# A change to a kernel

A Trainium2 kernel in Tile. Each change is traced through the code before it is run; then its result is given, and at the end why.

## The inputs

From the reference program:

~~~python
D_MODEL = 1024
BATCH = 1
SEQ = 512
DEPTH = 1
N_HEADS = 16
HEAD_DIM = 64
N_KV = 4
HPG = N_HEADS // N_KV
ATTN_DIM = N_HEADS * HEAD_DIM
KV_DIM = N_KV * HEAD_DIM
CMP_BLOCK = 32
CMP_STRIDE = 16
CMP_HIDDEN = 256
SEL_BLOCK = 64
N_SEL = 16
WINDOW = 512
Q_BLOCK = 128
FORCE_BONUS = 1e4
LRU_WIDTH = 1024
LRU_BLOCKS = 16
LRU_BW = LRU_WIDTH // LRU_BLOCKS
CONV_W = 4
LRU_C = 8.0
D_FF = -(-8 * D_MODEL // 768) * 256
IN_DIM = ATTN_DIM + 6 * KV_DIM + 3 * N_HEADS + 2 * LRU_WIDTH + 2 * D_MODEL
EPS = 1e-6
DEPTH_2 = 2
CHUNK = 64
QBLK = 128
POOL_WIDTH = D_MODEL
POOL_GROUPS = 4
POOL_GROUP = POOL_WIDTH // POOL_GROUPS
POOL_WINDOWS = (2, 4, 8, 16)
DIFF_QK_DIM = 128
DIFF_V_DIM = 2 * DIFF_QK_DIM
DIFF_HEADS = D_MODEL // DIFF_V_DIM
DIFF_QK_WIDTH = DIFF_HEADS * 2 * DIFF_QK_DIM
DIFF_V_WIDTH = DIFF_HEADS * DIFF_V_DIM
ROT_DIM = DIFF_QK_DIM // 4
ROPE_THETA = 500000.0
N_BRANCHES = 2
IN_WIDTH = POOL_WIDTH + 2 * DIFF_QK_WIDTH + DIFF_V_WIDTH + N_BRANCHES * D_MODEL
def setup_inputs(seed=0):
    out = dict(first_inputs(seed))
    for name, value in second_inputs(seed + 1).items():
        if name != "x":
            out[name + "_2"] = value
    return out
def setup_inputs(seed=0):
    import zlib
    import numpy as np
    out = dict(_drawn_inputs(seed))
    spreads = {}
    factors = {'norm1_g': 4.325,
     'q_norm_g': 8.0,
     'k_norm_g': 8.0,
     'cmp_pos_k': 8.0,
     'cmp_b1_k': 8.0,
     'cmp_b2_k': 21.795,
     'cmp_b1_v': 23.353,
     'cmp_b2_v': 8.0,
     'lru_ba': 8.0,
     'lru_bi': 8.0,
     'norm2_g': 3.099,
     'norm1_g_2': 2.991,
     'q_norm_g_2': 7.037,
     'k_norm_g_2': 6.734,
     'lam_k1_2': 3.096,
     'subln_g_2': 35.154,
     'pool_scale_2': 5.596,
     'norm2_g_2': 3.45}
    for name, (base, spread) in spreads.items():
        noise = np.random.default_rng([zlib.crc32(name.encode()), seed]).standard_normal(out[name].shape)
        drawn = base * np.exp(spread * noise) if base else spread * noise
        out[name] = __import__('jax').numpy.asarray(drawn.astype(out[name].dtype))
    for name, factor in factors.items():
        out[name] = (out[name] * factor).astype(out[name].dtype)
    return out
~~~

## The kernel

This version passes the check below. Parts that the changes do not touch are left out, as marked.

~~~python
import math
from contextlib import ExitStack
import numpy as np
import concourse.bass as bass
import concourse.tile as tile
from concourse import mybir
from concourse.masks import make_identity
from concourse._compat import with_exitstack
F32 = mybir.dt.float32
F32R = mybir.dt.float32r
I32 = mybir.dt.int32
AF = mybir.ActivationFunctionType
OP = mybir.AluOpType
PSUM = bass.MemoryType.PSUM
DRAM = bass.MemoryType.DRAM
P = 128
T = 512
NT = T // P
D = 1024
KC = D // P
FF = 2816
FC = FF // P
EPS = 1e-6
BIG = 1e30
GELU_C = math.sqrt(2.0 / math.pi)
SLOPES = [float(s) for s in np.power(2.0, -8.0 * np.arange(1, 17) / 16).astype(np.float32)]
COLS = {}
ROWS = {}
def _layout(table, items):
    o = 0
    for name, n in items:
        table[name] = (o, n)
        o += n
    return o
NCOL = _layout(COLS, [
    ("g1", 8), ("g2", 8), ("cw", 32), ("cb", 8), ("ba", 8), ("bi", 8), ("lam", 8),
    ("posk", 16), ("posv", 16),
    ("g1_0", 8), ("g1_1", 8), ("g2_0", 8), ("g2_1", 8), ("sub_0", 2), ("sub_1", 2), ("ps_0", 8), ("ps_1", 8),
])
NROW = _layout(ROWS, [
    ("qg", 64), ("kg", 192), ("b2k", 64), ("b2v", 64),
    ("qg_0", 128), ("qg_1", 128), ("kg_0", 128), ("kg_1", 128),
])
POOL_W = (2, 4, 8, 16)
class Piece:
    def __init__(self, ap, n=1024, name=""):
        self.ap = ap
        self.name = name
        self.n = n
        self.f = self.H = self.L = None
class Prog:
    def __init__(self):
        self.steps = []
    def add(self, fn, pieces=()):
        self.steps.append((list(pieces), fn))
class HL:
    __slots__ = ("H", "L")
    def __init__(self, H, L):
        self.H = H
        self.L = L
@with_exitstack
def two_blocks(ctx: ExitStack, tc: tile.TileContext, I, out, dbg=None, upto=None, on_step=None):
    nc = tc.nc
    PE, ACT, DVE, POOL, SP = nc.tensor, nc.scalar, nc.vector, nc.gpsimd, nc.sync
    const = ctx.enter_context(tc.tile_pool(name="const", bufs=1))
    slots = ctx.enter_context(tc.tile_pool(name="slots", bufs=1))
    wpool = ctx.enter_context(tc.tile_pool(name="wpool", bufs=1))
    tmp = ctx.enter_context(tc.tile_pool(name="tmp", bufs=1))
    psum = ctx.enter_context(tc.tile_pool(name="psum", bufs=1, space=PSUM))
    dram = ctx.enter_context(tc.tile_pool(name="dram", bufs=1, space=DRAM))
    NS = 70
    uid = [0]
    def nm(s):
        uid[0] += 1
        return f"{s}{uid[0]}"
    def slot(dt=F32, n=512):
        return slots.tile([P, n], dt, tag="s" if n == 512 else "s2", name=nm("s"), bufs=NS if n == 512 else 1)
    def tp(shape, dt=F32, tag="tmp", bufs=2):
        return tmp.tile(shape, dt, tag=tag, name=nm(tag), bufs=bufs)
    def bank(tag, bufs, shape=(P, 512), dt=F32):
        return psum.tile(list(shape), dt, tag=tag, name=nm(tag), bufs=bufs)
    def gbank(shape=(P, 512)):
        return bank("g", 3, shape)
    def sbank(shape=(P, 512)):
        return bank("s", 2, shape)
    def tbank(shape=(P, 512)):
        return bank("t", 2, shape)
    def obank(shape=(P, 512)):
        return bank("o", 1, shape)
    def f32(ap):
        return ap.bitcast(F32)
    def mm(o, l, r, start, stop):
        PE.matmul(o, l, r, start=start, stop=stop, skip_group_check=True)
    def tt(o, a, b, op, eng=None):
        (eng or DVE).tensor_tensor(o, a, b, op)
    def stt(o, a, s, b, op0, op1):
        DVE.scalar_tensor_tensor(o, a, s, b, op0=op0, op1=op1)
    def ts(o, a, s1, op0, s2=None, op1=None):
        if op1 is None:
            DVE.tensor_scalar(o, a, s1, None, op0=op0)
        else:
            DVE.tensor_scalar(o, a, s1, s2, op0=op0, op1=op1)
    def act(o, a, f, **kw):
        ACT.activation(o, a, f, **kw)
    def rsqrt(o, v, n):
        t = tp([P, n], tag="rq", bufs=2)
        DVE.tensor_scalar(t.bitcast(I32), v.bitcast(I32), 1, None, op0=OP.logical_shift_right)
        DVE.tensor_scalar(o.bitcast(I32), t.bitcast(I32), -1.0, float(0x5F3759DF), op0=OP.mult, op1=OP.add)
        for _ in range(3):
            tt(t, o, o, OP.mult)
            stt(t, t, -0.5, v, OP.mult, OP.mult)
            stt(o, t, 1.5, o, OP.add, OP.mult)
    def split(o, src, eng=None):
        act(o.H, src, AF.Copy)
        tt(o.L, src, f32(o.H), OP.subtract, eng)
    def dump(name, ap):
        if dbg is not None and name in dbg:
            SP.dma_start(dbg[name], ap)
    cols = const.tile([P, NCOL], F32, name="cols")
    SP.dma_start(cols, I["cols"])
    rows = const.tile([P, NROW], F32, name="rows")
    def col(name, i=0):
        o, _ = COLS[name]
        return cols[:, o + i:o + i + 1]
    def row(name, a=0, n=None):
        o, m = ROWS[name]
        return rows[:, o + a:o + a + (n or m)]
    ident = const.tile([P, P], F32, name="ident")
    make_identity(nc, ident)
    ones = const.tile([P, P], F32, name="ones")
    POOL.memset(ones, 1.0)
    def load(name, shape):
        t = const.tile(list(shape), F32, name=name)
        SP.dma_start(t, I[name])
        return t
    WF, WH = 3, 3
    stream = []
    state = {"dma": 0, "split": 0, "cur": 0}
    def w_dma(upto_i):
        while state["dma"] < min(upto_i, len(stream)):
            p = stream[state["dma"]]
            p.f = wpool.tile([P, 1024], F32, tag="wf", name=nm("wf"), bufs=WF)
            SP.dma_start(p.f[:, :p.n], p.ap)
            state["dma"] += 1
    def w_split(upto_i, pool_l=False):
        while state["split"] < min(upto_i, len(stream)):
            i = state["split"]
            w_dma(i + 1)
            p = stream[i]
            h = wpool.tile([P, 1024], F32R, tag="wh", name=nm("wh"), bufs=WH)
            act(h[:, :p.n], p.f[:, :p.n], AF.Copy)
            l = wpool.tile([P, 1024], F32R, tag="wl", name=nm("wl"), bufs=WH)
            tt(l[:, :p.n], p.f[:, :p.n], f32(h)[:, :p.n], OP.subtract, POOL if pool_l else DVE)
            p.H, p.L = h, l
            state["split"] += 1
    prog = Prog()
    mode = {"pool_l": False}
    def emit():
        stream.clear()
        for pieces, _ in prog.steps:
            stream.extend(pieces)
        for n, (pieces, fn) in enumerate(prog.steps):
            if on_step:
                on_step(n, pieces[0].name if pieces else fn.__qualname__.split(".")[-1] if "lambda" not in fn.__qualname__ else
                        "L" + str(fn.__code__.co_firstlineno))
            if pieces:
                w_split(state["cur"] + len(pieces), mode["pool_l"])
                state["cur"] += len(pieces)
            fn()
            if pieces:
                for p in pieces:
                    p.f = p.H = p.L = None
                w_dma(state["cur"] + WF - 1)
                w_split(state["cur"] + 2, mode["pool_l"])
    def fm_blocks(ps, piece, blocks, first, last):
        n = len(blocks)
        for i, (b, x) in enumerate(blocks):
            c = slice(b * P, (b + 1) * P)
            mm(ps, piece.H[:, c], x.H, first and i == 0, False)
            mm(ps, piece.H[:, c], x.L, False, False)
            mm(ps, piece.L[:, c], x.H, False, last and i == n - 1)
    def fm_unit(piece, xs, evac):
        def fn():
            ps = gbank()
            fm_blocks(ps, piece, list(enumerate(xs)), True, True)
            evac(ps)
        prog.add(fn, [piece])
    def fm_pair(pa, pb, xs, ea, eb, between=None):
        def fn():
            x = list(enumerate(xs))
            a, b = gbank(), gbank()
            fm_blocks(a, pa, x[:-1], True, False)
            fm_blocks(b, pb, x[:-1], True, False)
            fm_blocks(a, pa, x[-1:], False, True)
            fm_blocks(b, pb, x[-1:], False, True)
            if between:
                between()
            ea(a)
            eb(b)
        prog.add(fn, [pa, pb])
    def tm_unit(p0, p1, xs, part, last=None):
        W = {}
        def half(h):
            def fn():
                if h == 0:
                    W[0], W[1] = (p0.H, p0.L), (p1.H, p1.L)
                ps = gbank((P, 2, 256))
                for k in range(KC):
                    wH, wL = W[k // 4]
                    x = xs[k]
                    w = slice((k % 4) * 256, (k % 4 + 1) * 256)
                    for e in range(2):
                        t = 2 * h + e
                        c = slice(t * P, (t + 1) * P)
                        mm(ps[:, e, :], x.H[:, c], wH[:, w], k == 0 and e == 0, False)
                        mm(ps[:, e, :], x.H[:, c], wL[:, w], False, False)
                        mm(ps[:, e, :], x.L[:, c], wH[:, w], False, k == KC - 1 and e == 1)
                part(h, ps)
                if h == 1:
                    W.clear()
                    if last:
                        last()
            return fn
        return [lambda: prog.add(half(0), [p0, p1]), lambda: prog.add(half(1))]
    class Norm:
        pass
    def norm_begin():
        n = Norm()
        n.acc = None
        n.count = 0
        return n
    def scaled(x, gain):
        o = HL(slot(F32R), slot(F32R))
        act(o.H, x, AF.Copy, scale=gain)
        stt(o.L, x, gain, f32(o.H), OP.mult, OP.subtract)
        return o
    def norm_tile(n, k, x, gain):
        o = scaled(x, gain)
        if n.acc is None:
            n.acc = slot()
            tt(n.acc, x, x, OP.mult, POOL)
        else:
            sq = slot()
            if k == KC - 1:
                act(sq, x, AF.Square)
                tt(n.acc, n.acc, sq, OP.add)
            else:
                tt(sq, x, x, OP.mult, POOL)
                tt(n.acc, n.acc, sq, OP.add, POOL)
        return o
    def tok_rstd(accs, width):
        ps = tbank()
        for t in range(NT):
            for i, a in enumerate(accs):
                mm(ps[:, t:t + 1], a[:, t * P:(t + 1) * P], ones[:, 0:1], i == 0, i == len(accs) - 1)
        v = tp([P, NT], tag="rv", bufs=2)
        ts(v, ps[:, :NT], 1.0 / width, OP.mult, EPS, OP.add)
        r = tp([P, NT], tag="rt", bufs=2)
        rsqrt(r, v, NT)
        return r
    def tok_bcast(r):
        ps = tbank()
        d = slot()
        for t in range(NT):
            c = slice(t * P, (t + 1) * P)
            ts(d[:, c], ident, r[:, t:t + 1], OP.mult)
            mm(ps[:, c], ones, d[:, c], True, True)
        o = slot()
        act(o, ps, AF.Copy)
        return o
    def norm_end(n):
        n.r = tok_rstd(n.acc if isinstance(n.acc, list) else [n.acc], D)
        n.bc = tok_bcast(n.r)
    def transpose(o, i):
        PE.transpose(o, i, ident)
    xs = [None] * KC
    X = [None] * KC
# ... lines 278 to 299 left out
    S = {}
    def consts_1():
        SP.dma_start(rows, I["rows"].to_broadcast([P, NROW]))
        S["kgq"] = const.tile([P, 3, 64], F32, name="kgq")
# ... lines 304 to 324 left out
        t = [const.tile([P, 8], F32, name=f"sp{i}") for i in range(7)]
# ... lines 326 to 339 left out
        S["A"] = const.tile([P, 8], F32, name="spA")
        ts(S["A"], t[6], -4.0, OP.mult)
        S["hA"] = const.tile([P, 8], F32, name="sphA")
        ts(S["hA"], t[6], -2.0, OP.mult)
        S["hba"] = const.tile([P, 16], F32, name="hba")
        ts(S["hba"], cols[:, COLS["ba"][0]:COLS["ba"][0] + 16], 0.5, OP.mult)
    def wsrc(name, i):
        return Piece(I[name][i], name=f"{name}{i}")
    KV = {"k": [None] * 4, "v": [None] * 4}
    def cmp_unit(c, j):
        def evac(ps):
            for g, lo in ((2 * j, 0), (2 * j + 1, 64)):
                a = slot()
                tt(a[lo:lo + 64, :], ps[lo:lo + 64, :], n1.bc[lo:lo + 64, :], OP.mult)
                if lo == 0:
                    act(a[64:128, 0:511], a[0:64, 1:512], AF.Copy)
                else:
                    act(a[0:64, 1:512], a[64:128, 0:511], AF.Copy)
                KV[c][g] = a
        return wsrc("wcmp", (0 if c == "k" else 2) + j), evac
    Z = {}
    def cmp_z(c):
        pos = cols[:, COLS["pos" + c][0]:COLS["pos" + c][0] + 16]
        zf = [slot() for _ in range(4)]
        for q in range(4):
            POOL.memset(zf[q].rearrange("p (l g n) -> p l g n", l=4, g=4)[:, :, :, 31:32], 0.0)
            for g in range(4):
# ... lines 367 to 371 left out
                tt(z, s, pos[:, 4 * q:4 * q + 4, None].to_broadcast([P, 4, 31]), OP.add, POOL)
        zz = []
        for q in range(4):
            o = HL(slot(F32R), slot(F32R))
            split(o, zf[q])
            zz.append(o)
        Z[c] = zz
        KV[c] = None
    def cmp_hidden(c):
        st = {}
        for q in range(4):
            pc = wsrc("w1" + c, q)
            def fn(q=q, pc=pc):
# ... lines 385 to 394 left out
                if q == 3:
                    x1 = tp([P, 256], tag="c1")
                    tt(x1, ps, S["b1"][:, 256 * "kv".index(c):256 * "kv".index(c) + 256], OP.add)
                    S["hid" + c] = gelu2(x1, 256, "cg")
                    Z[c] = None
            prog.add(fn, [pc])
    def gelu2(x, n, tag):
        u = tp([P, n], tag=tag + "u")
        act(u, x, AF.Square)
        stt(u, u, 1.0 / 0.044715, x, OP.add, OP.mult)
        act(u, u, AF.Tanh, scale=GELU_C * 0.044715)
        stt(u, u, 1.0, x, OP.add, OP.mult)
        return u
    def cmp_out_k():
        hid = S["hidk"]
        pt = tbank((P, 2, 2 * P))
        for c in range(2):
            transpose(pt[:, c, :P], hid[:, c * P:(c + 1) * P])
        ht = tp([P, 2, P], tag="ht")
        act(ht, pt[:, :, :P], AF.Copy, scale=0.5)
        ps = tbank()
        for c in range(2):
            mm(ps[:, :64], ht[:, c, :], S["w2k"][:, c, :], c == 0, c == 1)
        kc = tp([P, 64], tag="kc")
        tt(kc, ps[:, :64], row("b2k"), OP.add)
        sq = tp([P, 64], tag="kcs")
        tt(sq, kc, kc, OP.mult)
        v = tp([P, 1], tag="kcv")
        DVE.tensor_reduce(v, sq, axis=mybir.AxisListType.X, op=OP.add)
        ts(v, v, 1.0 / 64, OP.mult, EPS, OP.add)
        r = tp([P, 1], tag="kcr")
        rsqrt(r, v, 1)
        kd = tp([P, 2, 64], tag="kd")
        for d in range(2):
            stt(kd[:, d, :], kc, r, S["kgq"][:, 0, :], OP.mult, OP.mult)
        pt = tbank()
        transpose(pt[:, :P], kd.rearrange("p a b -> p (a b)"))
        S["kcT"] = HL(const.tile([P, P], F32R, name="kcH"), const.tile([P, P], F32R, name="kcL"))
        split(S["kcT"], pt[:, :P])
    def cmp_out_v():
# ... lines 435 to 449 left out
        S["vc"] = const.tile([P, 4, P], F32R, name="vc")
        act(S["vc"][:, :, 0:64], vf, AF.Copy)
        tt(S["vc"][:, :, 64:128], vf, f32(S["vc"])[:, :, 0:64], OP.subtract)
    def nsa_gates():
        wg = slot()[:, :384].rearrange("p (k c) -> p k c", k=KC)
        g = cols[:, COLS["g1"][0]:COLS["g1"][0] + 8]
        tt(wg, S["wgs"], g[:, :, None].to_broadcast([P, KC, 48]), OP.mult)
        ps = tbank((P, NT, P))
        for t in range(NT):
            for k in range(KC):
                mm(ps[:, t, :48], X[k][:, t * P:(t + 1) * P], wg[:, k, :], k == 0, k == KC - 1)
        hr = tp([P, NT], tag="hr", bufs=1)
        ts(hr, n1.r, 0.5, OP.mult)
        S["gate"] = const.tile([P, NT, 48], F32, name="gate")
        for t in range(NT):
            act(S["gate"][:, t, :], ps[:, t, :48], AF.Tanh, scale=hr[:, t:t + 1])
        ts(S["gate"], S["gate"], 0.5, OP.mult, 0.5, OP.add)
        for k in range(KC):
            X[k] = None
    LR = [dict() for _ in range(KC)]
    lru = [None] * KC
    m1d = [dram.tile([P, 512], F32, name=f"m1d{k}") for k in range(KC)]
    t3d = [dram.tile([P, 512], F32, name=f"t3d{k}") for k in range(KC)]
    def lru_x(k):
        def evac(ps):
            xb = slot()
            tt(xb, ps, n1.bc, OP.mult)
            xc = slot()
            cw = COLS["cw"][0] + 4 * k
            ts(xc, xb, cols[:, cw + 3:cw + 4], OP.mult, col("cb", k), OP.add)
            for j in range(3):
                d = 3 - j
                stt(xc[:, d:], xb[:, :T - d], cols[:, cw + j:cw + j + 1], xc[:, d:], OP.mult, OP.add)
            LR[k]["xc"] = xc
        return wsrc("wlx", k), evac
    def lru_g(k):
        def evac(ps):
            x = slot()
            tt(x, ps, n1.bc, OP.mult)
            g = slot()
            act(g, x, AF.Square)
            stt(g, g, 1.0 / 0.044715, x, OP.add, OP.mult)
            act(g, g, AF.Tanh, scale=GELU_C * 0.044715)
            stt(g, g, 1.0, x, OP.add, OP.mult)
            LR[k]["g"] = g
        return wsrc("wlg", k), evac
    def lru_ri(k):
        L = LR[k]
        xc = L["xc"]
        pr, pi = sbank(), sbank()
        mm(pr, S["bd"][0, k // 4][:, k % 4, :], xc, True, True)
        mm(pi, S["bd"][1, k // 4][:, k % 4, :], xc, True, True)
        t1 = slot()
        act(t1, pr, AF.Tanh, scale=0.5, bias=S["hba"][:, k:k + 1])
        t2 = slot()
        act(t2, pi, AF.Tanh, scale=0.5, bias=S["hba"][:, 8 + k:9 + k])
        stt(xc, t2, 1.0, xc, OP.add, OP.mult)
        v0 = slot()
        act(v0, t1, AF.Exp, scale=S["A"][:, k:k + 1], bias=S["A"][:, k:k + 1])
        th = slot()
        act(th, t1, AF.Tanh, scale=S["hA"][:, k:k + 1], bias=S["hA"][:, k:k + 1])
        ts(v0, v0, 0.5, OP.mult, 0.5, OP.add)
        p = slot()
        stt(p, th, 1.0, v0, OP.subtract, OP.mult)
        stt(v0, p, 2.0, v0, OP.add, OP.mult)
        a = slot()
        stt(a, th, 1.0, v0, OP.add, OP.mult)
        tt(xc, xc, v0, OP.mult, POOL)
        L["th"], L["a"] = th, a
    def lru_sqrt(ks):
        for k in ks:
            act(LR[k]["th"], LR[k]["th"], AF.Sqrt, scale=-1.0)
    def lru_scan(k):
        L = LR[k]
        tt(L["xc"], L["xc"], L["th"], OP.mult, POOL)
        h = slot()
        DVE.tensor_tensor_scan(h, L["a"], L["xc"], 0.0, op0=OP.mult, op1=OP.add)
        stt(h, h, 0.5, L["g"], OP.mult, OP.mult)
        if k == 0:
            dump("lru0", h)
        lru[k] = HL(slot(F32R), slot(F32R))
        split(lru[k], h)
        LR[k] = None
    mg1 = [None] * KC
    def gate_t(store, name, k):
        def evac(ps):
            z = slot()
            tt(z, ps, n1.bc, OP.mult)
            store[k] = slot()
            act(store[k], z, AF.Tanh, scale=0.5)
        return wsrc(name, k), evac
    def mg1_unit(k):
        piece, ev = gate_t(mg1, "wmg1", k)
        def evac(ps):
            ev(ps)
            SP.dma_start(t3d[k], mg1[k])
        return piece, evac
    def o_lru(k):
        def evac(ps):
            m = slot()
            SP.dma_start(m, t3d[k])
            stt(m, m, 1.0, ps, OP.add, OP.mult)
            SP.dma_start(m1d[k], m)
        return wsrc("wol", k), evac
    QT, KT, VT = {}, {}, {}
    def heads_norm(zs, n, width, hs=None):
        sq = tp([P, NT * n, width], tag="hsq", bufs=1)
        act(sq, zs, AF.Square)
        ss = tp([P, NT * n], tag="hss")
        DVE.tensor_reduce(ss, sq, axis=mybir.AxisListType.X, op=OP.add)
        ts(ss, ss, 1.0 / width, OP.mult, EPS, OP.add)
        r = tp([P, NT * n], tag="hr_")
        rsqrt(r, ss, NT * n)
        return r
    def tok_evac(nrm, shape):
        zz = []
        def part(h, ps):
            if h == 0:
                zz.append(tp([P, NT, *shape], tag="zs", bufs=1))
            for e in range(2):
                t = 2 * h + e
                act(zz[0][:, t].rearrange("p a b -> p (a b)"), ps[:, e, :], AF.Copy, scale=nrm.r[:, t:t + 1])
        return part, zz
    def q_unit(g):
        part, zz = tok_evac(n1, (4, 64))
        def evac():
            zs = zz.pop()
            z3 = zs.rearrange("p t h d -> p (t h) d")
            r = heads_norm(z3, 4, 64)
            rr = r.rearrange("p (t h) -> p t h", t=NT)
            tt(rr, rr, S["hs"][:, None, 4 * g:4 * g + 4].to_broadcast([P, NT, 4]), OP.mult)
            tt(z3, z3, r[:, :, None].to_broadcast([P, 16, 64]), OP.mult)
            S["zq", g] = zs
        def tail():
            zs = S.pop(("zq", g))
            for hp in range(2):
                pt = tbank()
                for t in range(NT):
                    transpose(pt[:, t * P:(t + 1) * P], zs[:, t, 2 * hp:2 * hp + 2, :].rearrange("p a b -> p (a b)"))
                for e in range(2):
                    q = slot(F32R)
                    lo = 64 * e
                    act(q[0:64, :], pt[lo:lo + 64, :], AF.Copy)
                    tt(q[64:128, :], pt[lo:lo + 64, :], f32(q)[0:64, :], OP.subtract)
                    QT[4 * g + 2 * hp + e] = q
        return [wsrc("wq", 2 * g), wsrc("wq", 2 * g + 1)], part, evac, tail
    def kv_unit(g):
        part, zz = tok_evac(n1, (4, 64))
        def evac():
            zs = zz.pop()
            sq = tp([P, NT, 2, 64], tag="hsq", bufs=1)
            act(sq, zs[:, :, 0:2, :], AF.Square)
            ss = tp([P, NT * 2], tag="hss")
            DVE.tensor_reduce(ss, sq.rearrange("p t c d -> p (t c) d"), axis=mybir.AxisListType.X, op=OP.add)
            ts(ss, ss, 1.0 / 64, OP.mult, EPS, OP.add)
            r = tp([P, NT, 2], tag="hr_")
            rsqrt(r.rearrange("p t c -> p (t c)"), ss, NT * 2)
            kd = tp([P, NT, 2, 2, 64], tag="hsq", bufs=1)
            for c in range(2):
                tt(zs[:, :, c, :], zs[:, :, c, :], r[:, :, c:c + 1].to_broadcast([P, NT, 64]), OP.mult)
                for d in range(2):
                    tt(kd[:, :, c, d, :], zs[:, :, c, :],
                       S["kgq"][:, c + 1:c + 2, :].to_broadcast([P, NT, 64]), OP.mult)
            S["kd", g] = kd
            vs = []
            for c in range(2):
                v = slot(F32R)
                vv = v.rearrange("p (t e d) -> p t e d", t=NT, e=2)
                act(vv[:, :, 0, :], zs[:, :, 2 + c, :], AF.Copy)
                tt(vv[:, :, 1, :], zs[:, :, 2 + c, :], f32(vv)[:, :, 0, :], OP.subtract)
                vs.append(v)
            VT[g] = vs
        def tail():
            kd = S.pop(("kd", g))
            ks = []
            for c in range(2):
                pt = tbank()
                for t in range(NT):
                    transpose(pt[:, t * P:(t + 1) * P], kd[:, t, c].rearrange("p a b -> p (a b)"))
                o = HL(slot(F32R), slot(F32R))
                split(o, pt)
                ks.append(o)
            KT[g] = ks
        return [wsrc("wkv", 2 * g), wsrc("wkv", 2 * g + 1)], part, evac, tail
    PC = {}
    def cmp_scores(g):
        ps = sbank((P, NT, 4, 32))
        for i in range(NT):
            for hl in range(4):
                q = QT[4 * g + hl][:, i * P:(i + 1) * P]
                mm(ps[:, i, hl, :], q, S["kcT"].H[:, 32 * g:32 * g + 32], True, False)
                mm(ps[:, i, hl, :], q, S["kcT"].L[:, 32 * g:32 * g + 32], False, True)
        s = slot().rearrange("p (i h n) -> p i h n", i=NT, h=4)
        for hl in range(4):
            tt(s[:, :, hl, :], ps[:, :, hl, :], S["Dc"], OP.add)
        tt(s, s, S["sl"][:, None, 4 * g:4 * g + 4, None].to_broadcast([P, NT, 4, 32]), OP.mult)
        m = tp([P, NT, 4], tag="cm")
        DVE.tensor_reduce(m, s, axis=mybir.AxisListType.X, op=OP.max)
        ts(m, m, -1e25, OP.max)
        tt(s, s, m[:, :, :, None].to_broadcast([P, NT, 4, 32]), OP.subtract)
        act(s, s, AF.Exp)
        c = tp([P, NT, 4], tag="cs")
        DVE.tensor_reduce(c, s, axis=mybir.AxisListType.X, op=OP.add)
        ts(c, c, 1e-30, OP.max)
        DVE.reciprocal(c, c)
        gt = S["gate"].rearrange("p t (h b) -> p t h b", b=3)[:, :, 4 * g:4 * g + 4, 0]
        tt(c, c, gt, OP.mult)
        tt(s, s, c[:, :, :, None].to_broadcast([P, NT, 4, 32]), OP.mult)
        PC[g] = s
    def cmp_probs(g):
        s = PC[g]
        pt = tbank()
        for i in range(NT):
            transpose(pt[:, i * P:(i + 1) * P], s[:, i].rearrange("p a b -> p (a b)"))
        o = HL(slot(F32R), slot(F32R))
        split(o, pt)
        PC[g] = o
    PR, PTT = {}, {}
    def pcols(pr, i, a=0, b=None):
        t, o = ((pr[1], 0), (pr[2], 0), (pr[1], 128), (pr[0], 0))[i]
        return t[:, o + a:o + ((i + 1) * P if b is None else b)]
    def sc_group(h, br, tiles):
        g = h // 4
        key = (h, br)
        if key not in PR:
            PR[key] = ([slot(), slot(), slot()], tp([P, NT], tag="pm", bufs=3), tp([P, NT], tag="psm", bufs=3))
        pr, mx, sm = PR[key]
        ps = sbank()
        o = 0
        where = []
        for i in tiles:
            n = (i + 1) * P
            n2 = max(n, 256)
            q = QT[h][:, i * P:(i + 1) * P]
            mm(ps[:, o:o + n2], q, KT[g][br].H[:, :n2], True, False)
            mm(ps[:, o:o + n2], q, KT[g][br].L[:, :n2], False, True)
            where.append((i, n, o))
            o += n
        for i, n, o in where:
# ... lines 689 to 694 left out
    def sc_scale(h, br):
        pr, mx, sm = PR[h, br]
        c = tp([P, NT], tag="pc", bufs=2)
        DVE.reciprocal(c, sm)
        gt = S["gate"].rearrange("p t (h b) -> p t h b", b=3)[:, :, h, 1 + br]
        tt(c, c, gt, OP.mult)
        for i in range(NT):
            p = pcols(pr, i)
            if i >= 2:
                act(p, p, AF.Copy, scale=c[:, i:i + 1])
            else:
                ts(p, p, c[:, i:i + 1], OP.mult)
    def p_transpose(key, store, pr, grp):
        pt = tbank()
        js = ((0,), (1,), (2, 3))[grp]
        o = 0
        for j in js:
            for i in range(j, NT):
                transpose(pt[:, o:o + P], pcols(pr, i, j * P, (j + 1) * P))
                o += P
        t = HL(slot(F32R), slot(F32R))
        act(t.H[:, :o], pt[:, :o], AF.Copy)
        tt(t.L[:, :o], pt[:, :o], f32(t.H)[:, :o], OP.subtract)
        store.setdefault(key, []).append(t)
    def pt_cols(ts_, j):
        if j == 0:
            return ts_[0].H[:, :512], ts_[0].L[:, :512], 0
        if j == 1:
            return ts_[1].H[:, :384], ts_[1].L[:, :384], 128
        if j == 2:
            return ts_[2].H[:, :256], ts_[2].L[:, :256], 256
        return ts_[2].H[:, 256:384], ts_[2].L[:, 256:384], 384
    OB = {}
    attn = [None] * KC
    of = {}
# ... lines 730 to 758 left out
    def attn_split(k):
        attn[k] = HL(slot(F32R), slot(F32R))
        split(attn[k], of.pop(k))
    def chain(units):
        for u in units:
            fm_unit(u[0], xs, u[1])
    def tm_add(u):
        for f in tm_unit(u[0][0], u[0][1], xs, u[1], u[2]):
            f()
# ... lines 768 to 804 left out
    NSEQ = len(seq)
    fill = {}
    def at(n, f):
        fill.setdefault(n, []).append(f)
    for k in range(KC):
        u = o_lru(k)
        at(WOL[k], lambda u=u: fm_unit(u[0], lru, u[1]))
# ... lines 812 to 820 left out
        at(a, lambda u=u: fm_unit(u[0], xs, u[1]))
# ... lines 822 to 838 left out
        def second():
            if b:
                p_transpose(b, PTT, PR[b][0], 2)
                del PR[b]
            if a:
                sc_scale(*a)
# ... lines 845 to 855 left out
    def load_res():
        for k in range(KC):
            x1[k] = slot()
            SP.dma_start(x1[k], I["xT"][k])
        S["m1"] = [None] * KC
        for k in range(KC):
            S["m1"][k] = slot()
            SP.dma_start(S["m1"][k], m1d[k])
    def o_attn(k):
        def evac(ps):
            m = slot()
            stt(m, mg0[k], 1.0, ps, OP.add, OP.mult)
            tt(m, m, S["m1"][k], OP.add)
            merged[k] = HL(slot(F32R), slot(F32R))
            act(merged[k].H, m, AF.Copy, scale=0.5)
            stt(merged[k].L, m, 0.5, f32(merged[k].H), OP.mult, OP.subtract)
            mg0[k] = S["m1"][k] = None
        return wsrc("woa", k), evac
# ... lines 874 to 883 left out
    def residual(ps, k, norm, store, gname):
        tt(x1[k], ps, x1[k], OP.add)
        if norm is not None:
            store[k] = norm_tile(norm, k, x1[k], col(gname, k))
    def out_proj(name, src, norm, store, gname):
        def ev(k):
            return lambda ps: residual(ps, k, norm, store, gname)
        fm_pair(wsrc(name, 0), wsrc(name, 1), src, ev(0), ev(1))
        for k in range(2, KC):
            fm_unit(wsrc(name, k), src, ev(k))
# ... lines 894 to 896 left out
        def ev_gate(n):
            def evac(ps):
                z = slot()
                tt(z, ps, norm.bc, OP.mult)
                t = slot()
                act(t, z, AF.Tanh, scale=0.5)
                stt(t, t, 1.0, z, OP.add, OP.mult)
                tt(t, t, norm.bc, OP.mult, POOL)
                tg[n] = t
            return evac
        def ev_up(n):
            def evac(ps):
                f = slot()
                stt(f, ps, 0.5, tg.pop(n), OP.mult, OP.mult)
                hid[n] = HL(slot(F32R), slot(F32R))
                split(hid[n], f)
            return evac
# ... lines 914 to 937 left out
    def dump_x(name):
        def fn():
            if dbg is not None and name in dbg:
                for k in range(KC):
                    SP.dma_start(dbg[name][k], x1[k])
        prog.add(fn)
# ... lines 944 to 953 left out
    def consts_2():
# ... lines 955 to 959 left out
        for l in range(2):
# ... lines 961 to 963 left out
            tt(pr, lm[:, 0:2], lm[:, 2:4], OP.mult)
            e = tp([P, 2], tag="lme", bufs=1)
            DVE.tensor_reduce(e, pr, axis=mybir.AxisListType.X, op=OP.add)
            act(e, e, AF.Exp)
            S["lam", l] = const.tile([P, 1], F32, name=f"lamb{l}")
# ... lines 969 to 971 left out
            S["sub", l] = const.tile([P, 2], F32, name=f"sub{l}")
            o = COLS[f"sub_{l}"][0]
            ts(S["sub", l], cols[:, o:o + 2], 1.0 - li, OP.mult)
    def layer(l):
        nrm, X2 = nb[l], xb[l]
        mrg = [None] * KC
        A = [dict() for _ in range(4)]
        sc = 128.0 ** -0.5
        def qk_unit(h, which):
            w = ("wq2", "wk2")[which]
            part, zz = tok_evac(nrm, (2, P))
            def evac():
                zs = zz.pop()
                z3 = zs.rearrange("p t h d -> p (t h) d")
                r = heads_norm(z3, 2, 128)
                tt(z3, z3, r[:, :, None].to_broadcast([P, 8, P]), OP.mult)
                tt(z3, z3, row(("qg_%d", "kg_%d")[which] % l)[:, None, :].to_broadcast([P, 8, P]), OP.mult)
                cs = S["cos"][:, :, None, :].to_broadcast([P, NT, 2, 32])
                sn = S["sin"][:, :, None, :].to_broadcast([P, NT, 2, 32])
                z = zs[:, :, :, 0:32]
                m = slot().rearrange("p (t c d) -> p t c d", t=NT, c=2)
                tt(m[:, :, :, 32:48], z[:, :, :, 16:32], sn[:, :, :, 0:16], OP.mult)
                tt(m[:, :, :, 48:64], z[:, :, :, 0:16], sn[:, :, :, 16:32], OP.mult)
                tt(m[:, :, :, 0:32], z, cs, OP.mult)
                tt(z, m[:, :, :, 0:32], m[:, :, :, 32:64], OP.add)
                A[h]["z", which] = zs
            def tail():
                zs = A[h].pop(("z", which))
                o = []
                for c in range(2):
                    pt = tbank()
                    for t in range(NT):
                        transpose(pt[:, t * P:(t + 1) * P], zs[:, t, c, :])
                    x = HL(slot(F32R), slot(F32R))
                    split(x, pt)
                    o.append(x)
                A[h][which] = o
            return [wsrc(f"{w}_{l}", 2 * h), wsrc(f"{w}_{l}", 2 * h + 1)], part, evac, tail
        def v_unit(h):
            def part(b, ps):
                v = HL(slot(F32R), slot(F32R))
                A[h].setdefault("v", []).append(v)
                for e in range(2):
                    t = 2 * b + e
                    c = slice(e * 256, e * 256 + 256)
                    act(v.H[:, c], ps[:, e, :], AF.Copy, scale=nrm.r[:, t:t + 1])
                    stt(v.L[:, c], ps[:, e, :], nrm.r[:, t:t + 1], f32(v.H)[:, c], OP.mult, OP.subtract)
            return [wsrc(f"wv2_{l}", 2 * h), wsrc(f"wv2_{l}", 2 * h + 1)], part, None
        def u_unit(k):
            gi, w = k // 2, POOL_W[k // 2]
            def evac(ps):
# ... lines 1023 to 1036 left out
                split(o, f)
                A[gi]["pool"].append(o)
            return wsrc(f"wu2_{l}", k), evac
        def g_unit(k, which):
            def evac(ps):
                z = slot()
                tt(z, ps, nrm.bc, OP.mult)
                t = slot()
                act(t, z, AF.Tanh, scale=0.5)
                A[k // 2]["g", which, k % 2] = t
            return wsrc(("wga2_%d", "wgb2_%d")[which] % l, k), evac
        def pool_unit(gi):
            piece = Piece(I[f"wp2_{l}"][gi], 512, f"wp2_{l}{gi}")
            def fn():
                xs_ = A[gi].pop("pool")
                for n in range(2):
                    ps = gbank()
                    for k in range(2):
                        c = slice(k * 256 + n * P, k * 256 + (n + 1) * P)
                        mm(ps, piece.H[:, c], xs_[k].H, k == 0, False)
                        mm(ps, piece.H[:, c], xs_[k].L, False, False)
                        mm(ps, piece.L[:, c], xs_[k].H, False, k == 1)
                    t = A[gi]["g", 0, n]
                    ts(t, t, 1.0, OP.add)
                    stt(t, ps, col(f"ps_{l}", 2 * gi + n), t, OP.mult, OP.mult)
            prog.add(fn, [piece])
        def scores(h, c, tiles):
            st = A[h]
            if ("P", c) not in st:
                st["P", c] = ([slot(), slot(), slot()], tp([P, NT], tag="pm", bufs=3), tp([P, NT], tag="psm", bufs=3))
            pr, mx, smm = st["P", c]
            ps = sbank()
            q, k = st[0][c], st[1][c]
            o = 0
            where = []
            for i in tiles:
                n = (i + 1) * P
                n2 = max(n, 256)
                t = slice(i * P, (i + 1) * P)
                mm(ps[:, o:o + n2], q.H[:, t], k.H[:, :n2], True, False)
                mm(ps[:, o:o + n2], q.H[:, t], k.L[:, :n2], False, False)
                mm(ps[:, o:o + n2], q.L[:, t], k.H[:, :n2], False, True)
                where.append((i, n, o))
                o += n
            for i, n, o in where:
                p = pcols(pr, i)
                DVE.tensor_tensor_reduce(p, ps[:, o:o + n], S["M2"][:, 384 - 128 * i:512], -sc, 3.0e38,
                                         OP.add, OP.min, mx[:, i:i + 1])
            for i, n, o in where:
                p = pcols(pr, i)
                act(p, p, AF.Exp, scale=-1.0, bias=mx[:, i:i + 1], accum_out=smm[:, i:i + 1])
        def combine(h):
            st = A[h]
            p0, _, s0 = st["P", 0]
            p1, _, s1 = st["P", 1]
            c = tp([P, 2, NT], tag="c2")
            DVE.reciprocal(c[:, 0], s0)
            DVE.reciprocal(c[:, 1], s1)
            ts(c[:, 1], c[:, 1], S["lam", l], OP.mult)
            for i in range(NT):
                a = pcols(p0, i)
                b = pcols(p1, i)
                ts(b, b, c[:, 1, i:i + 1], OP.mult)
                stt(a, a, c[:, 0, i:i + 1], b, OP.mult, OP.subtract)
        def transposes(h, grp):
            p_transpose("pt", A[h], A[h]["P", 0][0], grp)
        def pv2(h, f):
            st = A[h]
            o = obank()
            for j in range(NT):
                v = st["v"][j // 2]
                c = slice((j % 2) * 256 + f * P, (j % 2) * 256 + (f + 1) * P)
                H, L, q0 = pt_cols(st["pt"], j)
                mm(o[:, q0:], v.H[:, c], H, j == 0, False)
                mm(o[:, q0:], v.H[:, c], L, False, False)
                mm(o[:, q0:], v.L[:, c], H, False, j == NT - 1)
            x = slot()
            act(x, o, AF.Copy)
            sq = slot()
            act(sq, o, AF.Square)
            st["o", f] = (x, sq)
            if f == 1:
                for kk in ("pt", "v", 0, 1, ("P", 0), ("P", 1)):
                    st.pop(kk)
        def sub_r(h):
            st = A[h]
            acc = st["o", 0][1]
            tt(acc, acc, st["o", 1][1], OP.add)
            st["r"] = tok_rstd([acc], 256)
        def sub_b(h):
            st = A[h]
            bc = tok_bcast(st["r"])
            for f in range(2):
                x, _ = st.pop(("o", f))
                stt(x, x, S["sub", l][:, f:f + 1], bc, OP.mult, OP.mult)
                t = st.pop(("g", 1, f))
                stt(x, t, 1.0, x, OP.add, OP.mult)
                p = st.pop(("g", 0, f))
                tt(x, x, p, OP.add)
                k = 2 * h + f
                mrg[k] = HL(slot(F32R), slot(F32R))
                act(mrg[k].H, x, AF.Copy, scale=0.5)
                stt(mrg[k].L, x, 0.5, f32(mrg[k].H), OP.mult, OP.subtract)
        qk = [[qk_unit(h, w) for w in range(2)] for h in range(4)]
        vv = [v_unit(h) for h in range(4)]
        def fm(u):
            return [lambda: fm_unit(u[0], X2, u[1])]
        def addf(f):
            return [lambda: prog.add(f)]
        def tm(u, tail=None):
            return tm_unit(u[0][0], u[0][1], X2, u[1], u[2])
        a, b = u_unit(0), u_unit(1)
        fm_pair(a[0], b[0], X2, a[1], b[1], between=lambda: norm_end(nrm))
        def qkv(h):
            return (tm(qk[h][0]) + tm(qk[h][1]) + tm(vv[h]) + addf(qk[h][0][3]) + addf(qk[h][1][3]))
        def uab(h, u=True):
            r = []
            if u:
                r += fm(u_unit(2 * h)) + fm(u_unit(2 * h + 1))
            r += fm(g_unit(2 * h, 0)) + fm(g_unit(2 * h + 1, 0))
            r += [lambda: pool_unit(h)]
            r += fm(g_unit(2 * h, 1)) + fm(g_unit(2 * h + 1, 1))
            return r
        def attn_steps(h):
            return [
                lambda: (scores(h, 0, (3,)), scores(h, 0, (0, 2))),
                lambda: (scores(h, 0, (1,)), scores(h, 1, (3,))),
                lambda: (scores(h, 1, (0, 2)), scores(h, 1, (1,))),
                lambda: combine(h),
                lambda: (transposes(h, 0), transposes(h, 1)),
                lambda: transposes(h, 2),
                lambda: pv2(h, 0),
                lambda: pv2(h, 1),
                lambda: sub_r(h),
                lambda: sub_b(h),
            ]
        def weave(units, steps):
            n = max(1, len(units))
            done = 0
            for i, u in enumerate(units):
                u()
                want = (i + 1) * len(steps) // n
                while done < want:
                    prog.add(steps[done])
                    done += 1
            for s in steps[done:]:
                prog.add(s)
        weave(qkv(0), [])
        weave(uab(0, False) + qkv(1), attn_steps(0))
        weave(uab(1) + qkv(2), attn_steps(1))
        weave(qkv(3) + uab(2), attn_steps(2))
        weave(uab(3), attn_steps(3))
        out_proj(f"wo2_{l}", mrg, nb2[l], xfb[l], f"g2_{l}")
        dump_x(f"xc{l}")
        ffn((f"wg2_{l}", f"wu2f_{l}", f"wd2_{l}"), xfb[l], nb2[l],
            nb[1] if l == 0 else None, xb[1] if l == 0 else None, "g1_1")
        dump_x(f"xd{l}")
    layer(0)
    layer(1)
    def store():
        for k in range(KC):
            SP.dma_start(out[k], x1[k])
    prog.add(store)
    if upto:
        prog.steps = prog.steps[:upto]
    emit()
def _fm(w):
    k, n = w.shape
    return w.reshape(k // P, P, n // P, P).transpose(2, 1, 0, 3).reshape(n // P, P, k)
def _tm(w):
    n = w.shape[1]
    return w.reshape(2, 4, P, n // 256, 256).transpose(3, 0, 2, 1, 4).reshape(n // 128, P, 1024)
def _down(w):
    b = w.reshape(FC, P, KC, P).transpose(2, 0, 1, 3).reshape(FC, 8, P, P)
    return b.transpose(0, 2, 1, 3).reshape(FC, P, 1024)
def _cols(v):
    return v.reshape(-1, P).T
def _consts():
    p = np.arange(P)[:, None]
    u = np.arange(512)[None, :] - 384
    dt = np.where(p - u >= 0, -(p - u).astype(np.float32), np.float32(-BIG)).astype(np.float32)
    t = (np.arange(NT)[None, :, None] * P + np.arange(P)[:, None, None])
    n = np.arange(32)[None, None, :]
    dc = t - (16 * n + 31)
    dc = np.where((dc >= 0) & (n < 31), -dc.astype(np.float32), np.float32(-BIG)).astype(np.float32)
    m2 = np.zeros((P, 512), np.float32)
    m2[:64, 448:] = -BIG
    pos = np.arange(T, dtype=np.float32)
    inv_freq = (500000.0 ** (-np.arange(0, 32, 2, dtype=np.float64) / 32)).astype(np.float32)
    ang = (pos[:, None] * inv_freq[None, :]).astype(np.float32).astype(np.float64)
    cos = np.cos(ang).astype(np.float32).reshape(NT, P, 16).transpose(1, 0, 2)
    sin = np.sin(ang).astype(np.float32).reshape(NT, P, 16).transpose(1, 0, 2)
    cos, sin = np.concatenate([cos, cos], axis=2), np.concatenate([-sin, sin], axis=2)
    inv = np.stack([1.0 / np.minimum(np.arange(16) + 1.0, w) for w in POOL_W]).astype(np.float32)
    sl = np.array(SLOPES, np.float64)
    return {
        "Dtab": dt, "Dctab": dc, "M2tab": m2, "cos": cos, "sin": sin,
        "inv": np.broadcast_to(inv[None], (P, 4, 16)),
        "hstab": np.broadcast_to((0.125 / sl).astype(np.float32)[None], (P, 16)),
        "sltab": np.broadcast_to(sl.astype(np.float32)[None], (P, 16)),
    }
def _prepare(inputs):
    a = {k: np.asarray(v) for k, v in inputs.items()}
    o = dict(_consts())
    o["xT"] = a["x"][0].T.reshape(KC, P, T)
    w = a["w_in"][0]
    q, kv, gs, lx, lg, m0, m1 = np.split(w, np.cumsum([1024, 1536, 48, 1024, 1024, 1024]), axis=1)
    kv = kv.reshape(D, 6, 4, 64)
    o["wq"] = _tm(q)
    o["wkv"] = _tm(kv[:, [2, 4, 3, 5]].transpose(0, 2, 1, 3).reshape(D, 1024))
    o["wcmp"] = _fm(kv[:, [0, 1]].reshape(D, 512))
    o["wgs"] = gs.reshape(KC, P, 48).transpose(1, 0, 2)
    o["wlx"], o["wlg"], o["wmg0"], o["wmg1"] = _fm(lx), _fm(lg), _fm(m0), _fm(m1)
    o["woa"], o["wol"], o["wo"] = _fm(a["w_o_attn"][0]), _fm(a["w_o_lru"][0]), _fm(a["w_out"][0])
    o["wg"], o["wu"], o["wd"] = _fm(a["w_gate"][0]), _fm(a["w_up"][0]), _down(a["w_down"][0])
    for c in "kv":
        o["w1" + c] = (a["cmp_w1_" + c][0].reshape(4, 4, P, 256).transpose(0, 2, 1, 3).reshape(4, P, 1024))
        o["w2" + c] = a["cmp_w2_" + c][0].reshape(2, P, 64).transpose(1, 0, 2)
    for n in ("wa", "wi"):
        o[n] = a["lru_" + n][0].reshape(KC, 2, 64, 64).transpose(1, 2, 0, 3)
    cols = {
        "g1": _cols(a["norm1_g"][0]), "g2": _cols(a["norm2_g"][0]),
        "cw": a["conv_w"][0][:, 0].reshape(4, KC, P).transpose(2, 1, 0).reshape(P, 32),
        "cb": _cols(a["conv_b"][0]), "ba": _cols(a["lru_ba"][0]), "bi": _cols(a["lru_bi"][0]),
        "lam": _cols(a["lru_lambda"][0]),
        "posk": a["cmp_pos_k"][0].reshape(16, P).T, "posv": a["cmp_pos_v"][0].reshape(16, P).T,
    }
    rows = {
        "qg": a["q_norm_g"][0], "kg": a["k_norm_g"][0].reshape(-1),
        "b2k": a["cmp_b2_k"][0], "b2v": a["cmp_b2_v"][0],
    }
    o["b1"] = np.concatenate([a["cmp_b1_k"][0], a["cmp_b1_v"][0]])[None]
    lam4 = np.stack([a["lam_q1_2"], a["lam_q2_2"], a["lam_k1_2"], a["lam_k2_2"]], axis=1)
    o["lam4"] = lam4[:, None]
    for l in range(2):
        u, q, k, v, ga, gb = np.split(a["w_in_2"][l], 6, axis=1)
        o[f"wu2_{l}"], o[f"wga2_{l}"], o[f"wgb2_{l}"] = _fm(u), _fm(ga), _fm(gb)
        o[f"wq2_{l}"], o[f"wk2_{l}"], o[f"wv2_{l}"] = _tm(q), _tm(k), _tm(v)
        o[f"wp2_{l}"] = a["pool_w_2"][l].reshape(4, 2, P, 256).transpose(0, 2, 1, 3).reshape(4, P, 512)
        o[f"wo2_{l}"] = _fm(a["w_out_2"][l])
        g, up = np.split(a["w_ffn_in_2"][l], 2, axis=1)
        o[f"wg2_{l}"], o[f"wu2f_{l}"], o[f"wd2_{l}"] = _fm(g), _fm(up), _down(a["w_ffn_out_2"][l])
        cols[f"g1_{l}"], cols[f"g2_{l}"] = _cols(a["norm1_g_2"][l]), _cols(a["norm2_g_2"][l])
# ... lines 1280 to 1284 left out
def kernel(**inputs):
# ... lines 1286 to 1289 left out
    aps = {k: nc.dram_tensor("in_" + k, v.shape, mybir.dt.from_np(v.dtype), kind="ExternalInput").ap()
           for k, v in arrays.items()}
    out = nc.dram_tensor("out_0_dram", (KC, P, T), F32, kind="ExternalOutput").ap()
# ... lines 1293 to 1298 left out
~~~

## The check

Each version is built for the chip and then run in the instruction-level simulator with its race detector on. The run must end, and the outputs must be finite and agree with the reference within bounds. A version can fail by a data race, a semaphore race, a deadlock, NaN or inf, wrong values, a read of memory that it has not written, or a refusal by the build. The simulator fills memory that was never written with NaN and refuses most reads of bytes that still belong to an earlier tile. Tile gives a tile its slot at its first write; tiles of one tag take their slots in the order in which the code first writes them, while other ready work may be reordered; a deadlock over slots is found when the kernel is built.

## Change 1, to the kernel above

~~~diff
--- before.py
+++ after.py
@@ -133,7 +133,7 @@
         t = const.tile(list(shape), F32, name=name)
         SP.dma_start(t, I[name])
         return t
-    WF, WH = 3, 3
+    WF, WH = 2, 3
     stream = []
     state = {"dma": 0, "split": 0, "cur": 0}
     def w_dma(upto_i):
@@ -565,7 +565,7 @@
         zz = []
         def part(h, ps):
             if h == 0:
-                zz.append(tp([P, NT, *shape], tag="zs", bufs=1))
+                zz.append(tp([P, NT, *shape], tag="zs", bufs=2))
             for e in range(2):
                 t = 2 * h + e
                 act(zz[0][:, t].rearrange("p a b -> p (a b)"), ps[:, e, :], AF.Copy, scale=nrm.r[:, t:t + 1])
@@ -1159,9 +1159,12 @@
             return r
         def attn_steps(h):
             return [
-                lambda: (scores(h, 0, (3,)), scores(h, 0, (0, 2))),
-                lambda: (scores(h, 0, (1,)), scores(h, 1, (3,))),
-                lambda: (scores(h, 1, (0, 2)), scores(h, 1, (1,))),
+                lambda: scores(h, 0, (3,)),
+                lambda: scores(h, 0, (0, 2)),
+                lambda: scores(h, 0, (1,)),
+                lambda: scores(h, 1, (3,)),
+                lambda: scores(h, 1, (0, 2)),
+                lambda: scores(h, 1, (1,)),
                 lambda: combine(h),
                 lambda: (transposes(h, 0), transposes(h, 1)),
                 lambda: transposes(h, 2),
~~~

### Trace

1. The hunks, in order.
- Hunk 1: `WF` 3 to 2. It touches tag "wf" in `wpool` ([128,1024] fp32, 4096 B per partition per slot) and the lookahead `w_dma(state["cur"] + WF - 1)`. `WH` stays 3 for "wh" and "wl".
- Hunk 2: tag "zs" in `tmp` goes from 1 to 2 slots. The shape is [128,4,4,64] or [128,4,2,128] fp32, 4096 B per partition.
- Hunk 3: `attn_steps` grows from 10 to 13 steps. The six `scores` calls keep their order, one per step. It touches `weave`'s placement, PSUM tags "s" (2), "t" (2), "o" (1), "g" (3), tags "pm" and "psm" (3), `slot()` lifetimes (70 slots), and the moment `A[h]` entries are read.

2. Space. Hunk 1 frees 4096 B and hunk 2 adds 4·256·4 = 4096 B, so the SBUF total is unchanged. PSUM stays at 3+2+2+1 = 8 banks. Every printed use of "wf" is in `w_dma` and every printed use of "zs" is in `tok_evac`, so each tag has one `bufs` value in the printed lines.

3. Can two "wf" slots deadlock? After a step with pieces the code runs `w_dma(cur + 1)` and then `w_split(cur + 2)`, which calls `w_dma(i + 1)` itself.
- First trip, a two-piece step: `w_split(2)` emits split 0 and split 1, whose DMAs are already emitted, and cur = 2. After `fn()`, `w_dma(3)` emits nothing: DMA 2 is already emitted. `w_split(4)` emits split 2, DMA 3, split 3.
- DMA 2 needs the slot of piece 0. Its only readers are `act(h...)` and `tt(l...)` of split 0, which do not need DMA 2. DMA 3 needs the slot of piece 1, freed by split 1.
- Split 3 needs the "wh" and "wl" slots of piece 0, freed by the matmuls of `fn()`, emitted earlier.
- Middle trip, one piece at cur = c: split already stands at c+2. After `fn()`, cur = c+1, `w_dma(c+2)` does nothing, and `w_split(c+3)` emits DMA c+2 and split c+2. The DMA takes the slot of piece c, long since split.
- After a two-piece step: DMA cur follows split cur−1, then split cur, DMA cur+1, split cur+1. After such a step at most one DMA stands ahead of its split, which fits in two slots.
- Last trip: `min(upto_i, len(stream))` bounds both counters.
With WF = 3 the call was `w_dma(cur + 2)`, the same final DMA count per step, so only the order of one DMA and one split differs. Apart from DMA 2, each "wf" slot wait points to an instruction written earlier.

4. Is `p.f` read after clearing? `p.f = p.H = p.L = None` hits only pieces below cur, which are already split. The second half of `tm_unit` uses `W[0], W[1]`, kept from half 0, and that bears on step 7.

5. Two "zs" slots. `part(0)` appends a new tile and `act(zz[0][:, t]...)` writes t = 0,1, then t = 2,3 in `part(1)`, the whole tile, before `evac` pops it. `tail` reads the stored handle `A[h].pop(("z", which))`. In `qkv` the order is q0, q1, k0, k1, v0, v1, qtail, ktail. The k tile is written while the q tile awaits its tail, so two slots match this order; with one slot k's write waited on a later-written transpose. The next head's q tile needs the q slot, freed by qtail earlier in the program. An added slot only removes waits. The block-1 sequencing of `q_unit` and `kv_unit` is left out and is not judged.

6. Weave by hand, `want = (i+1)*13 // n`. Steps are s0..s5 scores, s6 combine, s7 and s8 transposes, s9 and s10 pv2, s11 sub_r, s12 sub_b.
- `uab(0, False) + qkv(1)`: n = 5+8 = 13, one step per unit. ga0 s0, ga1 s1, pool s2, gb0 s3, gb1 s4, q0 s5, q1 s6, k0 s7, k1 s8, v0 s9, v1 s10, qtail s11, ktail s12.
- `uab(1) + qkv(2)`: n = 15, want = 0,1,2,3,4,5,6,6,7,8,9,10,11,12,13. s12 follows the last unit.
- `qkv(3) + uab(2)`: the same wants, with q0, q1 s0, k0 s1, k1 s2, v0 s3, v1 s4, qtail s5, ktail, then u s6 through gb1 s12.
- `uab(3)`: n = 7, want = 1,3,5,7,9,11,13. s11 and s12 follow gb1.
`sub_b` pops `("g", 1, f)` and `("g", 0, f)`. At i = n−1 want first reaches 13, so s12 always follows every unit, and those keys exist. `scores(h, ...)` reads `st[0]` and `st[1]`, set by the tails in the previous weave. `pv2` pops keys 0, 1 and ("P", c) after all scores and combine.

7. Does a step placed between the halves of a `tm_unit` block its weights? After half 0, `w_split(cur + 2)` emits two splits while p0 and p1 are still held. With WH = 3 the second of these needs p0's slot, freed only by half 1's matmuls, written later. The build must therefore defer that split past any ScalarE and VectorE work that half 1 depends on. Tile gives the slot at first write and reorders other ready work; by tag order, only "wh" and "wl" first writes queue behind this one. Steps in between (s5, s7, s9 in the first weave) use `slot()`, sbank, tbank and obank. None of them writes "wh" or "wl", so they can run and half 1 follows.
With WF = 2, the deferred split of piece c+3 holds its "wf" slot. DMA c+4 takes the slot of c+2, already split. DMA c+5 waits for split c+3, which waits only for half 1, and half 1 needs neither DMA. No cycle forms.

8. Tags "pm" and "psm", three slots each. ("P",0) is written at s0 and ("P",1) at s3. The `smm` tiles are read at s6 and the `mx` tiles by their Exp. The next head starts after s12, so two tiles are live against three slots. Tags "hsq" (1), "hss" and "hr_" are used inside one `evac` each in block 2.

9. PSUM. Each `scores` call takes one sbank. For tiles (0,2), i = 0 writes columns 0:256 with n = 128, and i = 2 then writes 128:512 with `start=True`, overwriting. Columns 0:128 are complete before that second start clears the bits, and the data stays. Tile 3 writes 0:512 and tile 1 writes 0:256. The reads 0:128, 128:512, 0:512 and 0:256 all lie in written columns. Splitting the lambdas changes none of this, and Tile orders the two-slot rotation.

10. The 70 slots. Do lifetimes grow? Old wants for n = 13 were 0,1,2,3,3,4,5,6,6,7,8,9,10: pv2 finished after v1/qtail and sub_b came last. In the new order pv2 finishes after v1 and sub_b is last. In the third weave the old pv2(h,1) came at i = 11 (120//15 = 8), the new at i = 12, one unit later, costing about one or two slots. The q and k HL tiles of head 2 (8 slots) are last read at s5, after qtail(3), which adds 4. The old last read came at i = 4, before qtail.
Rough peak at that point: x1 8, X2 16, mrg 8, bc 1, qk(2) 8, v(2) 4, P 6, v(3) 4, q(3) 4, about 59 plus transients. At i = 12 (pool and pv2): x1 8, X2 16, mrg 8, bc 1, qk(3) 8, v 8, pt 6, g 2, o 4, about 61 plus transients. Part of `u_unit` is left out, so the count is approximate, but it stays below 70. The order of slot release leaves some uncertainty.

11. Weighing. No arithmetic, operand or index changes, and no explicit wait is removed. The only fault left open is a slot deadlock at build, either from the slightly longer `slot()` lifetimes or from the narrower "wf" ring. The riskiest new access is DMA c+5 into a "wf" slot held by a deferred split. It is closed by `W[0], W[1] = (p0.H, p0.L), (p1.H, p1.L)`: half 1 needs only weights already split. The forecast is a pass.

Verdict before the run: it passes the check (chance of passing: 82 in 100).

### Result

The version passed the check.

## Why change 1 passed

A near version deadlocked:

~~~text
DeadlockException: Deadlock detected!
Tile zs1957_10218 (needed by I-10219, InstActivation from kernel.py::104) is waiting for a slot of tag 'zs' of pool 'tmp' (bufs=1); all of that tag's slots are held by zs1941_10060.
Tile wh1986_10397 (needed by I-10398, InstActivation from kernel.py::104) is waiting for a slot of tag 'wh' of pool 'wpool' (bufs=3); all of that tag's slots are held by wh1960_10225, wh1962_10229, wh1984_10393.
Tile wf2049_10707 (needed by I-10708, InstDMACopy from kernel.py::143) is waiting for a slot of tag 'wf' of pool 'wpool' (bufs=3); all of that tag's slots are held by wf1983_10391, wf2027_10614, wf2037_10661.
[cut]
~~~

From that version to this one:

~~~diff
--- before.py
+++ after.py
@@ -134,5 +134,5 @@
         SP.dma_start(t, I[name])
         return t
-    WF, WH = 3, 3
+    WF, WH = 2, 3
     stream = []
     state = {"dma": 0, "split": 0, "cur": 0}
@@ -566,5 +566,5 @@
         def part(h, ps):
             if h == 0:
-                zz.append(tp([P, NT, *shape], tag="zs", bufs=1))
+                zz.append(tp([P, NT, *shape], tag="zs", bufs=2))
             for e in range(2):
                 t = 2 * h + e
~~~

The weak place is the single "zs" tile ring. `qkv` orders the units `tm(qk[h][0]) + tm(qk[h][1]) + tm(vv[h]) + addf(qk[h][0][3]) + addf(qk[h][1][3])`. The q tile, kept as `A[h]["z", which] = zs`, is last read by the transposes of its `tail`, three units after k1. The k tile is first written earlier, by `act(zz[0][:, t]...)` in `part(0)`. Two tiles are live at once, and `tag="zs", bufs=2` gives each a slot.

The deciding rule is the check's: a tile gets its slot at its first write, and a slot cycle is found at build. The near version had the 13-step weave with `bufs=1`. Its message shows zs1957_10218 waiting for the slot held by zs1941_10060, the k tile behind the q tile: the 16 names from one to the other match the tiles that the code makes from q0 to k0 in the first 13-step weave. The held wh1960 and wh1962 are numbered just after zs1957, as the v unit's weights are. Likely the blocked k evacuation keeps its "g" bank, so the second half of v gets none of the three banks and leaves its weights unread; "wh" fills, and "wf" fills behind it. The message is cut, so the closing edge is not printed. "wf" stood at `bufs=3` there and this version passes with 2, so it was not the root.

The original kernel passed with `bufs=1`; its 10-step weave is the only difference from the near version, and the build could likely pull the q tail forward. `WF = 2` returns the 4096 B per partition that the second slot takes. `bufs=2` with `WF = 3` was not run.

On a chip. No chip run of this version is shown, and a pass in the simulator leaves that open.

The trace in hindsight. Step 5 decided it: two live "zs" tiles need two slots. It treated that hunk as harmless, not as what keeps the new weave from deadlocking.

Step 3, "the same final DMA count per step", holds on a recount: both versions end at cur+2.

Step 10, "one unit later", holds too: the old pv2(h,1) came at i = 11, and the new one, s10, comes at i = 12, where 13·13//15 = 11.

Steps 5 and 10 rested partly on left-out lines (block-1 sequencing, `u_unit`). The result settles the 70-slot and "wf" doubts for this build.

To carry over. When a change re-spaces interleaved steps, count for each small-`bufs` tag how many tiles are live between first write and last read in program order. A tag with fewer slots than that count depends on the build's reordering and can deadlock.
